# A change to a kernel

A Trainium2 kernel in raw Bass. Each change is traced through the code before it is run; then its result is given, and at the end why.

## The inputs

From the reference program:

~~~python
D_MODEL = 1024
BATCH = 1
SEQ = 256
DEPTH = 2
MEM_LEN = 256
CONV_DIM = 512
CONV_WIDTH = 3
MLA_HEADS = 8
QK_NOPE_DIM = 64
QK_ROPE_DIM = 32
V_HEAD_DIM = 64
Q_RANK = 384
KV_RANK = 256
ROPE_BASE = 10000.0
Q_BLOCK = 128
XATTN_HEADS = 4
XATTN_HEAD_DIM = D_MODEL // XATTN_HEADS
N_EXPERTS = 64
TOP_K = 8
N_GROUPS = 8
TOPK_GROUPS = 4
EXPERT_DIM = 256
SHARED_DIM = 256
ROUTE_SCALE = 2.5
LN_EPS = 1e-5
RMS_EPS = 1e-6
DEEPNORM_ALPHA = (2 * DEPTH) ** 0.25
DEEPNORM_BETA = (8 * DEPTH) ** -0.25
IN_SPLIT_SIZES = (CONV_DIM, CONV_DIM, CONV_DIM, Q_RANK, KV_RANK, QK_ROPE_DIM, D_MODEL, D_MODEL)
IN_DIM = 3 * CONV_DIM + Q_RANK + KV_RANK + QK_ROPE_DIM + 2 * D_MODEL
kernel_name = 'hybrid_conv_mla_memxattn_moe_deepnorm'
~~~

The reference program's inputs, by name, type and shape:

~~~text
x: float32 [1, 256, 1024]
mem: float32 [1, 256, 1024]
positions: int32 [1, 256]
w_in: float32 [2, 1024, 4256]
w_conv: float32 [2, 3, 1, 512]
w_conv_out: float32 [2, 512, 1024]
q_norm: float32 [2, 384]
w_uq: float32 [2, 384, 768]
kv_norm: float32 [2, 256]
w_uk: float32 [2, 256, 512]
w_uv: float32 [2, 256, 512]
w_attn_out: float32 [2, 512, 1024]
w_mix_out: float32 [2, 1024, 1024]
ln1_g: float32 [2, 1024]
ln1_b: float32 [2, 1024]
w_xq: float32 [2, 1024, 1024]
w_xk: float32 [2, 1024, 1024]
w_xv: float32 [2, 1024, 1024]
w_xo: float32 [2, 1024, 1024]
ln2_g: float32 [2, 1024]
ln2_b: float32 [2, 1024]
w_router: float32 [2, 1024, 64]
router_bias: float32 [2, 64]
w_gate: float32 [2, 64, 1024, 256]
w_up: float32 [2, 64, 1024, 256]
w_down: float32 [2, 64, 256, 1024]
ws_gate: float32 [2, 1024, 256]
ws_up: float32 [2, 1024, 256]
ws_down: float32 [2, 256, 1024]
ln3_g: float32 [2, 1024]
ln3_b: float32 [2, 1024]
~~~

## The kernel

This version passes the check below. Parts that the changes do not touch are left out, as marked.

~~~python
from contextlib import ExitStack
import numpy as np
import concourse.bass as bass
from concourse import mybir
ALU = mybir.AluOpType
ACT = mybir.ActivationFunctionType
AX_X = mybir.AxisListType.X
F32 = mybir.dt.float32
F32R = mybir.dt.float32r
I32 = mybir.dt.int32
P = 128
D_MODEL = 1024
SEQ = 256
DEPTH = 2
MEM_LEN = 256
# ... lines 16 to 28 left out
EXPERTS = 64
# ... lines 30 to 36 left out
ALPHA = (2 * DEPTH) ** 0.25
MLA_SCALE = QK ** -0.5
X_SCALE = X_DIM ** -0.5
TT = SEQ // P
KC = D_MODEL // P
BANK = 512
SLOT = KC * BANK
RING = 6
UNITS = 8
# ... lines 46 to 51 left out
PAIRS = EXPERTS // 2
BATCH = 4
BODY_PAIRS = 2 * BATCH
# ... lines 55 to 57 left out
PADDED = EXPERTS + 2 * BATCH
# ... lines 59 to 92 left out
PAR_BIAS = PAR_LN + 6 * KC
N_PAR = PAR_BIAS + EXPERTS
SMALL_LOADS = 1 + 3 * DEPTH
N_ROWS = DEPTH * PAR_LN
NORM_LOADS = 7
def build_trunk(nc, x, mem, positions, w_in, w_conv, w_conv_out, q_norm, w_uq, kv_norm, w_uk, w_uv,
                w_attn_out, w_mix_out, ln1_g, ln1_b, w_xq, w_xk, w_xv, w_xo, ln2_g, ln2_b,
                w_router, router_bias, w_gate, w_up, w_down, ws_gate, ws_up, ws_down, ln3_g, ln3_b, out):
    with ExitStack() as ctx:
        def sb(name, shape, dt=F32):
            return ctx.enter_context(nc.sbuf_tensor(name, shape, dt))
        def sem(name):
            return ctx.enter_context(nc.semaphore(name))
        ring = sb("ring", [P, RING, SLOT])
        memT = sb("memT", [P, KC, MEM_LEN])
        pos = sb("pos", [P, PADDED, TT])
        gates = sb("gates", [P, PADDED, TT])
# ... lines 110 to 120 stand in the diff
        rounds = sb("rounds", [1, DEPTH], I32)
        bodies = sb("bodies", [1, DEPTH + 1], I32)
        pos_i = sb("pos_i", [P, TT], I32)
        pos_f = small[:, 0:2]
        sumsq = small[:, 2:6]
        rstd = small[:, 6:10]
        row_max = small[:, 10:26].rearrange("p (h t) -> p h t", t=TT)
        row_sum = small[:, 26:42].rearrange("p (h t) -> p h t", t=TT)
        moments = small[:, 54:58]
        ln_rstd = small[:, 90:92]
        ln_shift = small[:, 92:94]
        group_score = small[:, 58:74]
        group_rank = small[:, 74:90]
        top8 = sb("top8", [P, TT, 8])
        gate_sum = sb("gate_sum", [P, TT])
        busiest = sb("busiest", [P, 4])
        bodies_f = sb("bodies_f", [1, 2])
        penalty = sb("penalty", [P, TT * GROUPS])
        stats = sb("stats", [P, TT, 12])
        minus_half = sb("minus_half", [P, 1])
        before_group = sb("before_group", [P, GROUPS * GROUPS])[:, :].rearrange("p (a b) -> p a b", a=GROUPS)
        inv_freq = sb("inv_freq", [P, HALF_ROPE])
        with (nc.sbuf_tensor("X", [P, TT, D_MODEL], F32) as X, nc.sbuf_tensor("XT", [P, KC, SEQ], F32) as XT,
              nc.sbuf_tensor("arena", [P, 20 * 1024], F32) as arena):
            pass
        out_hi = sb("out_hi", [P, D_MODEL], F32R)
        sel = sb("sel", [P, BATCH, 2, TT, SLOTS], F32R)
        sel_gate = sb("sel_gate", [P, BATCH, 2, TT, SLOTS])
        out_lo = sb("out_lo", [P, D_MODEL], F32R)
        selT = sb("selT", [P, 2, BATCH, P], F32R)
        sb("below_x", [P, 16 * 1024])
        x_lo = sb("x_lo", [P, TT, D_MODEL], F32R)
        x_hi = sb("x_hi", [P, TT, D_MODEL], F32R)
        K = 1024
        KEYS = 2 * K
        def view(at, *shape):
            n = int(np.prod(shape))
            v = arena[:, KEYS + at:KEYS + at + n]
            if len(shape) == 2:
                return v.rearrange("p (a b) -> p a b", a=shape[0])
            if len(shape) == 3:
                return v.rearrange("p (a b c) -> p a b c", a=shape[0], b=shape[1])
            return v
# ... lines 164 to 168 left out
        cqT = view(1280, Q_RANK // P, SEQ)
        ckvT = view(16 * K, KV_RANK // P, SEQ)
        kr = view(5 * K + 704, TT, ROPE)
        c_sb = view(6 * K, CONV_DIM // P, SEQ)
        u_pad = view(3 * K + 640, CONV_DIM // P, SEQ + 2)
        b_sb = view(4 * K + 704, CONV_DIM // P, SEQ)
        sgB = view(3 * K, KC, SEQ)
        q_cat = view(6 * K, TT, HEADS, QK)
        k_cat = view(6 * K + 1536, TT, HEADS, QK)
        S = view(6 * K, HEADS, 3 * P)
        yT = view(6 * K, KC, SEQ)
        qT = view(9 * K, HEADS, SEQ)
        kT = view(11 * K, HEADS, SEQ)
        V = view(13 * K, TT, HEADS * V_DIM)
        z = view(14 * K, CONV_DIM // P, SEQ)
        oT = view(15 * K, HEADS // 2, SEQ)
        sgA = view(16 * K, KC, SEQ)
        rope_t = view(11 * K, 4, TT * HEADS * HALF_ROPE)
        xkT = arena[:, 0:KEYS].rearrange("p (c m) -> p c m", c=KC)
        xkT_own = view(2 * K, KC // 2, MEM_LEN)
        xV_ahead = arena[:, 0:K].rearrange("p (t d) -> p t d", t=TT)
        xV = view(4 * K, TT, D_MODEL)
        xqT = view(6 * K, KC, SEQ)
        xS = view(8 * K, X_HEADS, TT * MEM_LEN)
        xpT = view(10 * K, X_HEADS, 2, SEQ)
        xoT = view(12 * K, KC, SEQ)
        def key_chunk(l, c):
            return xkT_own[:, c, :] if l > 0 and c < KC // 2 else xkT[:, c, :]
        def value_cols(l, m, h, c):
# ... lines 198 to 204 stand in the diff
        biased = view(3 * K + 128, TT, EXPERTS)
        masked = view(3 * K + 256, TT, EXPERTS)
        marked = view(3 * K + 384, TT, EXPERTS)
        chosen = view(3 * K + 512, TT, EXPERTS)
        weight = view(3 * K + 640, TT, EXPERTS)
        top2 = view(3 * K + 768, TT * GROUPS, 8)
        cmp_a = view(3 * K + 896, TT * GROUPS, GROUPS)
        cmp_b = view(4 * K, TT * GROUPS, GROUPS)
        ones = view(4 * K + 256, P)
        xg = view(2 * K, KC, BATCH, P)
        def gathered(b, c):
            return xg[:, c, :, :] if b == 0 else xg[:, c % 2::2, c // 2, :]
        def gathered_pair(b, c, k):
            return xg[:, c, k, :] if b == 0 else xg[:, 2 * k + c % 2, c // 2, :]
        ahead = view(6 * K, UNITS - RING, SLOT)
        unit = [ring[:, u, :] if u < RING else ahead[:, u - RING, :] for u in range(UNITS)] + [arena[:, 0:SLOT]]
        hid = hidden[:, 0:EXPERT_DIM]
        hidT = hidden[:, EXPERT_DIM:].rearrange("p (c s) -> p c s", c=2)
        gated = hidden[:, :].rearrange("p (k t) -> p k t", k=BATCH)
# ... lines 224 to 228 left out
        moe_sum = [ctx.enter_context(nc.psum_tensor(f"moe_sum{b}", [P, BANK], F32)) for b in range(4)]
# ... lines 230 to 250 left out
        dve_order = sem("dve_order")
# ... lines 252 to 286 left out
        gather_filled = [sem("gather_filled_a"), sem("gather_filled_b")]
        gather_ready = [sem("gather_ready_a"), sem("gather_ready_b")]
# ... lines 289 to 291 left out
        straight_done = sem("straight_done")
# ... lines 293 to 306 left out
            def take(ins, l, stage, i=0):
                b, k = job(stage, i)
                return tell(ins, taken[b], l * BANK_USES[b] + k)
# ... lines 310 to 322 left out
        def wait_taken(eng, l, stage, count=None, first=0):
            last = {}
            for i in range(first, JOBS[stage] if count is None else first + count):
# ... lines 326 to 329 left out
        def in_halves(q, j):
            return q < 3 if j == 0 else q >= BATCH if j is None else False
        def gathers_on(j):
            return j is not None and j < LONG_BODIES - 1
        def in_ring(l, n):
            return n % LONG if n < LONG_ENDS[l] else (n - LONG_ENDS[l]) % UNITS
        def order_of(l, j, m):
            n = j * 3 * BODY_PAIRS + m
            return n + AHEAD_UNITS if l < DEPTH - 1 and j >= AHEAD_AT else n
# ... lines 339 to 342 left out
        def place_of(l, m, j):
            if j is None:
# ... lines 345 to 347 left out
        def units_used(u, l, base, body, j):
            if u == UNITS:
                return l * (LONG_ENDS[0] // LONG)
            n = body * RING_USES - l if j is None else base * RING_USES
            return n + (l + 1) * DENSE_USES if u < RING else n + DEPTH
# ... lines 353 to 364 left out
        def _(sp):
# ... lines 366 to 376 left out
            def late_down(l):
                return l == DEPTH - 1
            def sources(name, l, s):
# ... lines 380 to 414 left out
                return [(down, layer_of(ws_down, l).rearrange("(k p) n -> p k n", p=P)),
                        (chunks(s, KC, EXPERTS, 2 * D_MODEL), layer_of(w_router, l).rearrange("(p k) n -> p k n", k=KC))]
# ... lines 417 to 441 left out
            def wait_unit_read(m, pairs, halves):
                q, part = divmod(m - UNITS, 3)
                if part == 2:
                    alone(sp, down_filled[1], snap(sp, pairs + (q + 1)))
                else:
                    split = q >= 0 and in_halves(q, None)
                    alone(sp, gate_up_done, snap(sp, halves + (2 * q + (part if split else 1) + 1)))
            def wait_place_read(l, n, base):
                last = max(i for i in range(n) if in_ring(l, i) == in_ring(l, n))
                for i in range(AHEAD_UNITS):
                    if l < DEPTH - 1 and last == ahead_order(i):
                        alone(sp, memory_filled, 2 * i + 2)
                        return
                if l < DEPTH - 1 and last > ahead_order(0):
                    last -= AHEAD_UNITS
                q, part = divmod(last, 3)
                if part == 2:
                    alone(sp, down_filled[1], snap(sp, (base + 1) * BODY_PAIRS + (q + 1)))
                else:
                    split = in_halves(q % BODY_PAIRS, q // BODY_PAIRS)
                    alone(sp, gate_up_done, snap(sp, (base + 1) * (2 * BODY_PAIRS) + (2 * q + (part if split else 1) + 1)))
            more, start = sp.alloc_register("sp_rounds"), sp.alloc_register("sp_start")
            base = 0
            for l in range(DEPTH):
                for n, name in enumerate(LOADS):
# ... lines 467 to 481 left out
                    if l == 0 and n == 0:
                        sp.dma_start(X[:, :, :], x2.rearrange("(t p) d -> p t d", p=P)).then_inc(x_loaded, 16)
                load_ln(l, ln2_g, ln2_b, 1)
                def load_unit(m, pair_first, j=None, experts=range(2)):
                    u, (q, part) = place_of(l, m, j)[0], divmod(m, 3)
                    for i in experts:
                        dst = unit[u][:, i * SLOT // 2:(i + 1) * SLOT // 2]
                        if part == 2:
                            dst = dst.rearrange("p (k n) -> p k n", k=2)
                            src = e_down[bass.ds(pair_first + i, 1)].rearrange("o p k d -> (o p) k d")
                        elif in_halves(q, j):
                            dst = dst.rearrange("p (e n) -> p e n", e=2)
                            src = (e_gate, e_up)[i][bass.ds(pair_first, 2), :, part * (KC // 2):(part + 1) * (KC // 2), :
                                                    ].rearrange("e p k f -> p e (k f)")
                        else:
                            dst = dst.rearrange("p (k n) -> p k n", k=KC)
                            src = (e_gate, e_up)[i][bass.ds(pair_first + part, 1)].rearrange("o p k f -> (o p) k f")
                        sp.dma_start(dst, src).then_inc(slot_loaded[u], 16)
                first = [l * EXPERTS + 2 * q for q in range(BODY_PAIRS)]
# ... lines 501 to 523 left out
                def load_body(body, pair_firsts):
                    pairs, halves = snap(sp, (body + 1) * BODY_PAIRS), snap(sp, (body + 1) * (2 * BODY_PAIRS))
                    for m in range(UNITS * RING_USES):
                        wait_unit_read(m, pairs, halves)
# ... lines 528 to 536 left out
                def firsts(i):
                    return [l * EXPERTS + i * (2 * BODY_PAIRS) + 2 * q for q in range(BODY_PAIRS)]
                for j in range(LONG_BODIES):
                    if j == AHEAD_AT and l < DEPTH - 1:
# ... lines 541 to 555 left out
                base = sp.value_load(bodies[0:1, l + 1:l + 2], min_val=BODIES * (l + 1), max_val=4 * BODIES * DEPTH)
            out_tiles = out.rearrange("o (t p) d -> p (o t) d", p=P)
            sp.wait_ge(layer_done, 1)
            sp.dma_start(out_tiles[:, 0, :], X[:, 0, :]).then_inc(out_stored, 16)
            for half in range(2):
                cols = slice(half * BANK, (half + 1) * BANK)
                sp.wait_ge(layer_done, half + 2)
                sp.dma_start(out_tiles[:, 1, cols], X[:, 1, cols]).then_inc(out_stored, 16)
            sp.wait_ge(out_stored, 48)
        @block.gpsimd
        def _(pool):
# ... lines 567 to 569 left out
            step(pool.memset(earlier[:, :], 0.0))
# ... lines 571 to 579 left out
            tell(pool.affine_select(out=earlier[:, :], in_=earlier[:, :], compare_op=ALU.is_ge, fill=1.0,
                                    base=0, pattern=[[-1, P]], channel_multiplier=1), consts_ready, 2)
            pool.wait_ge(x_loaded, 16)
            for j, w in enumerate((ln1_g, ln1_b, ln2_g, ln2_b, ln3_g, ln3_b)):
                pool.dma_start(par_all[:, :, PAR_LN + j * KC:PAR_LN + (j + 1) * KC],
                               w.rearrange("l (p k) -> p l k", k=KC)).then_inc(norm_loaded, 16)
            pool.dma_start(par_all[:, :, PAR_BIAS:], router_bias.partition_broadcast(P)).then_inc(norm_loaded, 16)
# ... lines 587 to 590 left out
            for l in range(DEPTH):
# ... lines 592 to 612 left out
                def apply_norm(which, t):
# ... lines 614 to 616 left out
                    step(pool.tensor_tensor(X[:, t, :], XN[:, t, :], gb[:, 0, :], ALU.mult))
                    settle()
                    ins = pool.tensor_tensor(X[:, t, :], X[:, t, :], gb[:, 1, :], ALU.add)
# ... lines 620 to 631 left out
                if l < DEPTH - 1:
# ... lines 633 to 636 left out
        def _(pe):
# ... lines 638 to 660 left out
            def accumulate(dst, pairs, arrived=None):
                for k, (a, b) in enumerate(pairs):
                    if arrived:
                        arrived(k)
                    mm = pe.matmul(dst, a, b, start=(k == 0), stop=(k == len(pairs) - 1))
# ... lines 666 to 683 left out
            for u in range(RING, UNITS):
                pe.sem_inc(slot_loaded[u], 32 * DEPTH)
# ... lines 686 to 719 left out
            def by_feature(l, stage, i, src, weights, at=0, arrived=None, count=2):
                w = open_job(l, stage, i)
                k = weights.shape[1]
                for m in range(count):
                    cols = slice(at + m * P, at + (m + 1) * P)
                    mm = accumulate(w[:, m * SEQ:(m + 1) * SEQ], [(weights[:, c, cols], src[:, c, :]) for c in range(k)],
# ... lines 726 to 733 left out
            for l in range(DEPTH):
# ... lines 735 to 747 left out
                for i in range(2):
                    own_keys(l, "xk0", s, i, first_weights if l == 0 and i == 0 else None)
                    if l == 0 and i == 0:
                        pe.wait_ge(small_loaded, SMALL_LOADS * 16)
                        pe.transpose(moe_sum[0][:, 0:N_ROWS], par_rows[0:N_ROWS, :], ident[0:N_ROWS, 0:N_ROWS]
# ... lines 753 to 796 left out
                for h in range(HEADS):
# ... lines 798 to 802 left out
                    mm = pe.matmul(w[:, P:3 * P], qT[0:QK, h, P:SEQ], kT[0:QK, h, :], start=True, stop=True)
# ... lines 804 to 819 left out
                for i in range(2):
# ... lines 821 to 823 left out
                    for pair in range(2):
                        for half in range(2):
                            h = 4 * i + 2 * pair + half
                            dst = w[half * V_DIM:(half + 1) * V_DIM, pair * SEQ:(pair + 1) * SEQ]
                            vh = slice(h * V_DIM, (h + 1) * V_DIM)
                            pe.matmul(dst, V[:, 0, vh], pT[:, h, 0:SEQ], start=True, stop=False)
                            mm = pe.matmul(dst[:, P:SEQ], V[:, 1, vh], pT[:, h, SEQ:3 * P], start=False, stop=True)
# ... lines 831 to 875 left out
                def attend(h):
                    wait_job(l, "xpT", h)
                    w = open_job(l, "xoT", h)
                    for c in range(2):
                        mm = accumulate(w[:, c * SEQ:(c + 1) * SEQ],
# ... lines 881 to 886 left out
                transpose_probs(2)
                attend(1)
                transpose_probs(3)
                attend(2)
                attend(3)
                def first_tile(k):
                    if k == 2:
                        transpose_tile(l, "xT2", 2, 0)
                for i in range(4):
                    s = wait_load(uses, f"xo{i % 2}")
                    by_token(l, "xo", i, i // 2, xoT, chunks(s, KC, BANK), BANK,
# ... lines 898 to 904 stand in the diff
                                      [(XT[:, c, t * P:(t + 1) * P],
                                        ring[:, s, 2 * D_MODEL + c * EXPERTS:2 * D_MODEL + c * EXPERTS + P])
                                       for c in range(KC)], tile_arrives(l, "xT2", t))
                slot = wait_load(uses, "shared")
                def share(t, w, part):
                    weights = chunks(slot, KC, EXPERT_DIM, (part // 2) * SLOT // 2)
                    cols = slice((part % 2) * P, (part % 2 + 1) * P)
                    return accumulate(w[:, part * P:(part + 1) * P],
                                      [(weights[:, c, cols], XT[:, c, t * P:(t + 1) * P]) for c in range(KC)])
                route(0)
                w = open_job(l, "shared", 0)
# ... lines 916 to 921 left out
                w = open_job(l, "shared", 1)
                for part in range(3):
                    share(1, w, part)
                pe.wait_ge(chosen_ready, l + 1)
                place = open_job(l, "place")
                both = chosen.rearrange("p t e -> p (t e)")
                pe.matmul(place[:, 0:2 * EXPERTS], earlier[:, :], both, start=True, stop=True)
                mm = pe.matmul(place[:, 2 * EXPERTS:4 * EXPERTS], ones, both, start=True, stop=True)
                close_job(mm, "place")
                close_job(share(1, w, 3), "shared", 1)
# ... lines 932 to 940 stand in the diff
                            for c in range(2):
                                mm = add_shared(t, half, c)
                    mm.then_inc(shared_down, 1)
                if l < DEPTH - 1:
                    add_all_shared()
                def gather(c, bank):
                    dst = work[bank][:, :].rearrange("p (k t s) -> p k t s", t=TT, s=SLOTS)
                    for t in range(TT):
                        src = sel[:, :, :, t, :].rearrange("p k e s -> p (k e) s")
                        for part in (x_hi, x_lo):
                            mm = pe.matmul(dst[:, :, t, :], part[:, t, c * P:(c + 1) * P], src,
                                           start=(part is x_hi), stop=(part is x_lo))
                    mm.then_inc(gather_filled[c % 2], 1)
                def transpose_gated(bank):
                    for k in range(BATCH):
# ... lines 956 to 960 left out
                    if last > seen.get(b, -1):
                        pe.wait_ge(taken[b], l * BANK_USES[b] + last)
                        seen[b] = last
                pe.wait_ge(ident_r_ready, 1)
                pe.wait_ge(x_split_ready, l * TT + TT)
                def gather_first(batch, between=None):
                    pe.wait_ge(sel_ready, snap(pe, batch + (l + 1)))
                    for c in range(KC):
                        if c >= 3:
                            pe.wait_ge(gather_ready[(c - 3) % 2], snap(pe, batch * (KC // 2) + ((c - 3) // 2 + 1)))
# ... lines 971 to 977 stand in the diff
                gather_first(snap(pe, base * 2))
                def add_input(i):
                    t, half = i // 2, i % 2
                    for part in (x_hi, x_lo):
# ... lines 982 to 1000 stand in the diff
                def expert_body(body, j=None):
                    loaded = [snap(pe, units_used(u, l, base, body, j) * 32) for u in (0, RING, UNITS)]
                    pairs = snap(pe, body * BODY_PAIRS)
                    batch = snap(pe, body * 2)
                    selections = snap(pe, body * 2 + l)
                    if j is None:
                        pe.wait_ge(gather_ready[0], snap(pe, batch * (KC // 2)))
                        pe.wait_ge(gated_ready, batch)
                        def finish_last():
                            scatter_straight(1, BATCH - 1, pairs)
                            scatter_crossed(1, BATCH - 1, pairs)
                        gather_first(batch, finish_last)
                    for q in range(BODY_PAIRS):
                        b, k = q // BATCH, q % BATCH
# ... lines 1015 to 1022 left out
                        for c in range(KC):
                            if halves and c == KC // 2:
                                arrived.append(wait_unit(3 * q + 1))
                            if k == 0:
                                pe.wait_ge(gather_ready[c % 2], (batch + b) * (KC // 2) + (c // 2 + 1))
                            for e in range(2):
                                if halves:
                                    w = arrived[c * 2 // KC].rearrange("p (w e k n) -> p w e k n", w=2, e=2, k=KC // 2
                                                                       )[:, :, e, c % (KC // 2), :]
                                else:
                                    w = arrived[e].rearrange("p (w k n) -> p w k n", w=2, k=KC)[:, :, c, :]
                                rows = slice(e * TT * SLOTS, (e + 1) * TT * SLOTS)
                                mm = pe.matmul(work[0][rows, :],
                                               gathered_pair(b, c, k)[:, rows],
# ... lines 1037 to 1048 stand in the diff
                            pe.wait_ge(gather_ready[0], (batch + (b + 1)) * (KC // 2) + k)
                            if k == 3:
                                pe.wait_ge(gated_ready, batch + (b + 2))
                            if l < DEPTH - 1 and j == AHEAD_AT and q == 0:
                                pe.wait_ge(memory_taken, 2 * AHEAD_UNITS)
                            gather(2 * k, 3)
                            gather(2 * k + 1, 2)
                        pe.wait_ge(hid_ready, pairs + (q + 1))
                        for c in range(2):
                            mm = pe.transpose(work[0][:, c * P:(c + 1) * P], hid[:, c::2], ident[:, :])
                        mm.then_inc(hidT_filled, 1)
                        if scatters:
                            scatter_crossed((b - (k == 0)) % 2, (k - 1) % BATCH, pairs + q)
                        pe.wait_ge(hidT_ready, pairs + (q + 1))
# ... lines 1063 to 1080 left out
                def memory_ahead():
                    weights = []
                    for i in range(AHEAD_UNITS):
                        u, n = in_ring(l, ahead_order(i)), uses_of(l, ahead_order(i))
                        credit = DENSE_USES if u < RING else DEPTH
                        pe.wait_ge(slot_loaded[u], (credit + n) * 32)
                        weights.append(unit[u].rearrange("p (k n) -> p k n", k=KC))
                        for part in range(2):
                            bank = (0, 3)[part]
                            if i == 0 and bank == 3:
                                pe.wait_ge(gather_ready[0], (base + AHEAD_AT) * 2 * (KC // 2) + KC // 2)
                            if i == 1:
                                pe.wait_ge(memory_taken, part + 1)
                            if i == 0:
                                for m in range(2):
                                    cols = slice((2 * part + m) * P, (2 * part + m + 1) * P)
                                    mm = accumulate(work[bank][:, m * SEQ:(m + 1) * SEQ],
                                                    [(weights[0][:, c, cols], memT[:, c, :]) for c in range(KC)])
                            else:
                                mm = accumulate(work[bank][:, :],
                                                [(memT[:, c, part * P:(part + 1) * P], weights[1][:, c, :])
# ... lines 1102 to 1104 left out
                for j in range(LONG_BODIES):
                    if j == AHEAD_AT and l < DEPTH - 1:
# ... lines 1107 to 1116 left out
                done = pe.value_load(bodies[0:1, l + 1:l + 2], min_val=BODIES * (l + 1), max_val=4 * BODIES * DEPTH)
                scatter_straight(1, BATCH - 1, done * BODY_PAIRS)
                scatter_crossed(1, BATCH - 1, done * BODY_PAIRS)
        @block.scalar
        def _(act):
# ... lines 1122 to 1124 left out
            for at, w in ((PAR_Q, q_norm), (PAR_KV, kv_norm), (PAR_CONV, w_conv.rearrange("l w o d -> l (w o d)"))):
                v = w.rearrange("l (c p) -> l c p", p=P)
                for n in range(DEPTH):
# ... lines 1128 to 1137 left out
            def norm_transposed(l, stage, which):
                for i in (0, 2):
                    w = wait_filled(act, l, stage, i)
                    for c in range(2):
                        k = PAR_LN + 2 * which * KC + 2 * i + c
                        ins = act.activation(XT[:, 2 * i + c, :], w[:, c * SEQ:(c + 1) * SEQ], ACT.Identity,
                                             scale=par[:, k:k + 1], bias=par[:, k + KC:k + KC + 1])
# ... lines 1145 to 1147 left out
            def tile_transposed(l, stage, which, t):
                w = wait_filled(act, l, stage, 2 * t)
                for c in range(KC // 2):
                    k = PAR_LN + 2 * which * KC + c
                    ins = act.activation(XT[:, c, t * P:(t + 1) * P], w[:, c * P:(c + 1) * P], ACT.Identity,
                                         scale=par[:, k:k + 1], bias=par[:, k + KC:k + KC + 1])
# ... lines 1154 to 1156 left out
            def normalize(l, which, tiles=range(TT)):
                for t in tiles:
                    act.wait_ge(ln_shift_ready, l * 6 + (2 * which + t + 1))
                    if which == 2:
                        for half in range(2):
                            act.activation(XN[:, t, half * BANK:(half + 1) * BANK], moe_sum[2 * t + half][:, :],
# ... lines 1163 to 1165 left out
                    act.activation(XN[:, t, 0:BANK], X[:, t, 0:BANK], ACT.Identity, scale=ln_rstd[:, t:t + 1],
# ... lines 1167 to 1178 left out
            for l in range(DEPTH):
# ... lines 1180 to 1214 left out
                def exps(g):
                    act.wait_ge(max_ready, l * 2 + (g + 1))
                    for h in range(4 * g, 4 * g + 4):
                        for t, cols in ((0, slice(0, P)), (1, slice(P, 3 * P))):
                            ins = act.activation(S[:, h, cols], S[:, h, cols], ACT.Exp, scale=MLA_SCALE,
# ... lines 1220 to 1243 left out
                for h in range(X_HEADS):
                    act.wait_ge(xmax_ready, l * X_HEADS + (h + 1))
                    w = wait_filled(act, l, "xscores", h)
                    for t in range(TT):
                        cols = slice(t * MEM_LEN, (t + 1) * MEM_LEN)
                        ins = act.activation(xS[:, h, cols], w[:, cols], ACT.Exp, scale=X_SCALE,
# ... lines 1250 to 1260 left out
                def round_input(t):
                    act.copy(by_chunk(x_hi, t), in_chunks(X, t)).then_inc(x_hi_ready, 1)
# ... lines 1263 to 1269 left out
                take(act.activation(score, w[:, 0:TT * P].rearrange("p (t e) -> p t e", t=TT)[:, :, 0:EXPERTS], ACT.Sigmoid),
                     l, "router")
                for t in range(TT):
                    if t == 1:
                        act.wait_ge(ln_applied, l * 3 + 3)
                        round_input(1)
                    w = wait_filled(act, l, "shared", t)
                    act.activation(shared_act[:, :, t * P:(t + 1) * P], w[:, 0:2 * P].rearrange("p (m t) -> p m t", m=2),
                                   ACT.Silu).then_inc(shared_act_ready, 1)
                def take_gather(b, c, bank, count):
                    act.wait_ge(gather_filled[c % 2], count)
                    act.copy(gathered(b, c), work[bank][:, :].rearrange("p (k n) -> p k n", k=BATCH)
                             ).then_inc(gather_ready[c % 2], 1)
                def take_gated(bank, count):
                    act.wait_ge(gated_filled, count)
                    act.copy(gated, work[bank][:, :].rearrange("p (k t) -> p k t", k=BATCH)).then_inc(gated_ready, 1)
# ... lines 1286 to 1292 stand in the diff
                def expert_body(body, j):
                    pairs = snap(act, body * BODY_PAIRS)
                    halves = snap(act, body * (2 * BODY_PAIRS))
                    batch = snap(act, body * 2)
                    if j is None:
                        gather_first(batch)
                    for q in range(BODY_PAIRS):
                        b, k = q // BATCH, q % BATCH
                        early = b == 0 or gathers_on(j)
                        act.wait_ge(gate_up_done, halves + 2 * (BODY_PAIRS + q + 1))
                        if k == 3 and early:
# ... lines 1304 to 1309 left out
                        for half in range(2):
                            act.wait_ge(down_filled[half], pairs + (q + 1 + BODY_PAIRS * half))
                            act.copy(out_hi[:, half * BANK:(half + 1) * BANK], work[1 + half][:, :]
# ... lines 1313 to 1318 left out
                if l < DEPTH - 1:
# ... lines 1320 to 1337 left out
                done = act.value_load(bodies[0:1, l + 1:l + 2], min_val=BODIES * (l + 1), max_val=4 * BODIES * DEPTH)
                normalize(l, 2, range(TT) if l < DEPTH - 1 else (1,))
                restart()
        @block.vector
        def _(dve):
# ... lines 1343 to 1352 left out
            step(dve.memset(par[:, PAR_LN + 4 * KC:PAR_LN + 5 * KC], 1.0))
            step(dve.memset(par[:, PAR_LN + 5 * KC:PAR_LN + 6 * KC], 0.0))
            dve.wait_ge(x_loaded, 16)
            for t in range(TT):
                for half in range(2):
                    cols = slice(half * BANK, (half + 1) * BANK)
                    dve.tensor_copy(XN[:, t, cols], X[:, t, cols]).then_inc(norm_ready[half], 1)
# ... lines 1360 to 1362 left out
            step(dve.tensor_copy(par_all[:, :, 0:PAR_LN], moe_sum[0][:, 0:N_ROWS].rearrange("p (l n) -> p l n", l=DEPTH)))
# ... lines 1364 to 1387 left out
            def add_and_normalize(l, stage, which, between=None):
# ... lines 1389 to 1394 left out
                for t in range(TT):
                    for half in range(2):
                        if between and t == 1 and half == 1:
                            between()
                        cols = slice(half * BANK, (half + 1) * BANK)
                        if stage:
                            w = wait_filled(dve, l, stage, 2 * t + half)
                            take(dve.scalar_tensor_tensor(out=X[:, t, cols], in0=X[:, t, cols], scalar=ALPHA,
# ... lines 1403 to 1405 left out
                        step(dve.bn_stats(stats[:, t, 6 * half:6 * half + 6],
                                          X[:, t, cols] if stage else moe_sum[2 * t + half][:, :]))
# ... lines 1408 to 1410 left out
                    tell(dve.tensor_scalar(moments[:, 2 * t + 1:2 * t + 2], moments[:, 2 * t + 1:2 * t + 2],
                                           LN_EPS if stage else LN_EPS / ALPHA ** 2, None, ALU.add), moments_ready,
                         l * 6 + (2 * which + t + 1))
                    if stage:
                        shift(t)
                        tell(dve.tensor_scalar(XN[:, t, BANK:], X[:, t, BANK:], moments[:, 2 * t:2 * t + 1],
# ... lines 1417 to 1420 left out
                if l < DEPTH - 1:
# ... lines 1422 to 1426 left out
                for half in range(2):
                    cols = slice(half * BANK, (half + 1) * BANK)
                    step(dve.scalar_tensor_tensor(out=centred[:, cols], in0=moe_sum[half][:, :],
                                                  scalar=moments[:, 0:1], in1=gb[:, 0, cols],
# ... lines 1431 to 1434 left out
                tell(dve.scalar_tensor_tensor(out=X[:, 0, :], in0=centred, scalar=ln_rstd[:, 0:1],
                                              in1=gb[:, 1, :], op0=ALU.mult, op1=ALU.add), layer_done, 1)
                for half in range(2):
                    cols = slice(half * BANK, (half + 1) * BANK)
                    dve.wait_ge(norm_ready[half], l * 6 + 7)
                    step(dve.tensor_tensor(X[:, 1, cols], XN[:, 1, cols], gb[:, 0, cols], ALU.mult))
                settle()
                for half in range(2):
                    cols = slice(half * BANK, (half + 1) * BANK)
                    tell(dve.tensor_tensor(X[:, 1, cols], X[:, 1, cols], gb[:, 1, cols], ALU.add), layer_done, half + 2)
            def norm_transposed(l, stage, which):
                for i in (1, 3):
                    w = wait_filled(dve, l, stage, i)
                    for c in range(2):
                        k = PAR_LN + 2 * which * KC + 2 * i + c
                        ins = dve.tensor_scalar(XT[:, 2 * i + c, :], w[:, c * SEQ:(c + 1) * SEQ],
                                                par[:, k:k + 1], par[:, k + KC:k + KC + 1], ALU.mult, ALU.add)
# ... lines 1452 to 1454 left out
            def tile_transposed(l, stage, which, t):
                w = wait_filled(dve, l, stage, 2 * t + 1)
                for j in range(KC // 2):
                    c = KC // 2 + j
                    k = PAR_LN + 2 * which * KC + c
                    ins = dve.tensor_scalar(XT[:, c, t * P:(t + 1) * P], w[:, j * P:(j + 1) * P],
                                            par[:, k:k + 1], par[:, k + KC:k + KC + 1], ALU.mult, ALU.add)
# ... lines 1462 to 1466 left out
            for l in range(DEPTH):
                base = done
                then(dve.tensor_copy(par[:, 0:PAR_LN], par_all[:, bass.ds(l, 1), 0:PAR_LN].rearrange("p o n -> p (o n)")))
# ... lines 1470 to 1486 left out
                for i, chunks_of in enumerate(([(cqT, 0), (cqT, 1)], [(cqT, 2)], [(ckvT, 0), (ckvT, 1)])):
                    w = wait_filled(dve, l, "rankT", i)
                    for j, (dst, c) in enumerate(chunks_of):
                        g = (PAR_Q if dst is cqT else PAR_KV) + c
                        ins = dve.tensor_scalar(dst[:, c, :], w[:, j * SEQ:(j + 1) * SEQ], par[:, g:g + 1], None,
                                                ALU.mult)
                    take(ins, l, "rankT", i)
                for k in range(CONV_WIDTH):
                    for c in range(CONV_DIM // P):
                        g = PAR_CONV + k * (CONV_DIM // P) + c
                        if k == 0:
                            step(dve.tensor_scalar(z[:, c, :], u_pad[:, c, 0:SEQ], par[:, g:g + 1], None, ALU.mult))
                        else:
                            step(dve.scalar_tensor_tensor(out=z[:, c, :], in0=u_pad[:, c, k:k + SEQ], scalar=par[:, g:g + 1],
# ... lines 1501 to 1542 left out
                step(dve.tensor_copy(par[:, PAR_LN:], par_all[:, bass.ds(l, 1), PAR_LN:].rearrange("p o n -> p (o n)")))
# ... lines 1544 to 1608 left out
                tile_transposed(l, "xT2", 1, 1)
                def split(t):
                    dve.wait_ge(x_hi_ready, l * TT + (t + 1))
                    dve.tensor_tensor(by_chunk(x_lo, t), in_chunks(X, t), by_chunk(x_hi, t).bitcast(F32),
                                      ALU.subtract).then_inc(x_split_ready, 1)
                step(dve.memset(ones, 1.0))
                split(0)
                wait_taken(dve, l, "router")
                bias = par[:, PAR_BIAS:PAR_BIAS + EXPERTS].unsqueeze(1).to_broadcast([P, TT, EXPERTS])
                then(dve.tensor_tensor(biased, score, bias, ALU.add))
                for t in range(TT):
# ... lines 1620 to 1631 stand in the diff
                share(0)
                for t in range(TT):
                    gs = group_score[:, t * GROUPS:(t + 1) * GROUPS]
                    other = gs.unsqueeze(1).to_broadcast([P, GROUPS, GROUPS])
                    own = gs.unsqueeze(2).to_broadcast([P, GROUPS, GROUPS])
                    rows = slice(t * GROUPS, (t + 1) * GROUPS)
                    step(dve.tensor_tensor(cmp_a[:, rows, :], other, own, ALU.is_gt))
                    then(dve.tensor_tensor(cmp_b[:, rows, :], other, own, ALU.is_equal))
                    then(dve.tensor_tensor(cmp_b[:, rows, :], cmp_b[:, rows, :], before_group, ALU.mult))
                    then(dve.tensor_tensor(cmp_a[:, rows, :], cmp_a[:, rows, :], cmp_b[:, rows, :], ALU.add))
                then(dve.tensor_reduce(group_rank, cmp_a, AX_X, ALU.add))
                then(dve.tensor_scalar(penalty[:, :], group_rank, TOP_GROUPS - 0.5, MASKED, ALU.is_gt, ALU.mult))
                then(dve.tensor_tensor(masked.rearrange("p t (g e) -> p (t g) e", g=GROUPS),
                                       biased.rearrange("p t (g e) -> p (t g) e", g=GROUPS),
                                       penalty[:, :].unsqueeze(2).to_broadcast([P, TT * GROUPS, EXPERTS // GROUPS]),
# ... lines 1647 to 1651 left out
                tell(dve.tensor_scalar(chosen, marked, TAKEN, None, ALU.is_equal), chosen_ready, l + 1)
# ... lines 1653 to 1656 left out
                then(dve.tensor_scalar(pos_t[:, :, 0:EXPERTS], chosen, -FAR, FAR, ALU.mult, ALU.add))
                step(dve.tensor_tensor(pos_t[:, :, 0:EXPERTS], pos_t[:, :, 0:EXPERTS],
                                       w[:, 0:TT * EXPERTS].rearrange("p (t e) -> p t e", t=TT), ALU.add))
                take(dve.tensor_reduce(busiest[:, 0:1], w[:, TT * EXPERTS:2 * TT * EXPERTS], AX_X, ALU.max), l, "place")
                settle()
                def build_sel(first):
                    dve.tensor_tensor(
                        sel[:, :, :, :, :].rearrange("p k e t s -> p (k e t) s"),
                        pos[:, first, :].rearrange("p e t -> p (e t)").unsqueeze(2).to_broadcast([P, 2 * BATCH * TT, SLOTS]),
                        iota[:, :].unsqueeze(1).to_broadcast([P, 2 * BATCH * TT, SLOTS]), ALU.is_equal
                    ).then_inc(sel_ready, 1)
                def build_gated(first, count):
                    alone(dve, sel_ready, count)
                    dve.tensor_tensor(
                        sel_gate[:, :, :, :, :].rearrange("p k e t s -> p (k e t) s"),
                        sel[:, :, :, :, :].rearrange("p k e t s -> p (k e t) s").bitcast(F32),
                        gates[:, first, :].rearrange("p e t -> p (e t)").unsqueeze(2).to_broadcast([P, 2 * BATCH * TT, SLOTS]),
# ... lines 1674 to 1678 left out
                def take_gather(b, c, bank, count):
                    dve.wait_ge(gather_filled[1], count)
                    dve.tensor_copy(gathered(b, c), work[bank][:, :].rearrange("p (k n) -> p k n", k=BATCH)
                                    ).then_inc(gather_ready[1], 1)
                build_sel(slice(0, 2 * BATCH))
                share(1)
                step(dve.tensor_scalar(pos[:, EXPERTS:PADDED, :], pos[:, 0:2 * BATCH, :], -float(SLOTS), None, ALU.add))
                then(dve.tensor_tensor(weight, score, chosen, ALU.mult))
                then(dve.tensor_reduce(gate_sum[:, :], weight, AX_X, ALU.add))
                then(dve.reciprocal(gate_sum[:, :], gate_sum[:, :]))
                then(dve.tensor_scalar(gate_sum[:, :], gate_sum[:, :], ROUTE_SCALE / ALPHA, None, ALU.mult))
                gates_t = gates[:, :, :].rearrange("p e t -> p t e")
                then(dve.tensor_tensor(gates_t[:, :, 0:EXPERTS], weight,
                                       gate_sum[:, :].unsqueeze(2).to_broadcast([P, TT, EXPERTS]), ALU.mult))
                then(dve.tensor_copy(gates[:, EXPERTS:PADDED, :], gates[:, 0:2 * BATCH, :]))
                build_gated(slice(0, 2 * BATCH), snap(dve, base * 2 + (l + 1)))
# ... lines 1695 to 1701 stand in the diff
                for n in range(2, P // SLOTS):
                    then(dve.tensor_scalar(busiest[:, 2:3], busiest[:, 0:1], float(n * SLOTS), None, ALU.is_gt))
                    then(dve.tensor_tensor(busiest[:, 1:2], busiest[:, 1:2], busiest[:, 2:3], ALU.add))
                step(dve.tensor_copy(rounds[:, l:l + 1], busiest[0:1, 1:2]))
                then(dve.tensor_copy(bodies_f[:, 0:1], bodies[:, l:l + 1]))
                then(dve.scalar_tensor_tensor(out=bodies_f[:, 1:2], in0=busiest[0:1, 1:2], scalar=float(BODIES),
                                              in1=bodies_f[:, 0:1], op0=ALU.mult, op1=ALU.add))
                tell(dve.tensor_copy(bodies[:, l + 1:l + 2], bodies_f[:, 1:2]), routing_ready, l + 1)
                restart()
                def expert_body(body, i, j):
                    pairs = snap(dve, body * BODY_PAIRS)
                    batch = snap(dve, body * 2)
                    selections = snap(dve, body * 2 + l)
                    upcoming = [bass.ds(i * (4 * BATCH) + (b + 1) * 2 * BATCH, 2 * BATCH) for b in range(2)]
                    if j is None:
                        upcoming = [bass.ds(dve.snap(i * (4 * BATCH) + (b + 1) * 2 * BATCH, min_val=0,
                                                     max_val=PADDED - 2 * BATCH), 2 * BATCH) for b in range(2)]
                        gather_first(batch)
                    for q in range(BODY_PAIRS):
                        b, k = q // BATCH, q % BATCH
# ... lines 1722 to 1726 left out
                        dve.wait_ge(silu_ready, pairs + (q + 1))
# ... lines 1728 to 1730 left out
                        dve.wait_ge(hidT_filled, pairs + (q + 1))
# ... lines 1732 to 1735 left out
                        for half in range(2):
                            cols = slice(half * BANK, (half + 1) * BANK)
                            dve.wait_ge(hi_ready[half], pairs + (q + 1))
                            dve.tensor_tensor(out_lo[:, cols], work[1 + half][:, :], out_hi[:, cols].bitcast(F32),
# ... lines 1740 to 1756 left out
                done = dve.value_load(bodies[0:1, l + 1:l + 2], min_val=BODIES * (l + 1), max_val=4 * BODIES * DEPTH)
# ... lines 1758 to 1778 left out
~~~

## The check

Each version is built for the chip and then run in the instruction-level simulator with its race detector on. The run must end, and the outputs must be finite and agree with the reference within bounds. A version can fail by a data race, a semaphore race, a deadlock, NaN or inf, wrong values, a read of memory that it has not written, or a refusal by the build. The simulator fills memory that was never written with NaN and refuses most reads of bytes that still belong to an earlier tile.

## Change 1, to the kernel above

~~~diff
--- before.py
+++ after.py
@@ -110,11 +110,12 @@
         hidden = sb("hidden", [P, 2 * EXPERT_DIM])
         slot_gate = sb("slot_gate", [P, 2, BATCH])
         ident = sb("ident", [P, P])
-        earlier = sb("earlier", [P, P])
+        tables = sb("tables", [P, (DEPTH + 1) * N_PAR + P])
+        par_all = tables[:, 0:DEPTH * N_PAR].rearrange("p (l n) -> p l n", l=DEPTH)
+        par = tables[:, DEPTH * N_PAR:(DEPTH + 1) * N_PAR]
+        earlier = tables[:, (DEPTH + 1) * N_PAR:]
         ident_r = sb("ident_r", [P, P], F32R)
         iota = sb("iota", [P, SLOTS])
-        par_all = sb("par_all", [P, DEPTH, N_PAR])
-        par = sb("par", [P, N_PAR])
         cos = sb("cos", [P, TT, HALF_ROPE])
         sin = sb("sin", [P, TT, HALF_ROPE])
         small = sb("small", [P, 96])
@@ -198,7 +199,7 @@
             at = h * X_DIM + c * P
             return xV_ahead[:, m, at - BANK:at - BANK + P] if l > 0 and at >= BANK else xV[:, m, at:at + P]
         centred = view(2 * K, D_MODEL)
-        sharedT_of = [view(5 * K + 512, 2, SEQ), X[:, 0, 0:2 * SEQ].rearrange("p (c t) -> p c t", c=2)]
+        sharedT_of = [view(5 * K + 512, 2, SEQ), tables[:, 0:2 * SEQ].rearrange("p (t c n) -> p c t n", t=TT, c=2)]
         w_down_late = memT[:, :, :].rearrange("p c m -> p (c m)").rearrange("p (k n) -> p k n", k=2)
         shared_act = view(2 * K + 512, 2, SEQ)
         score = view(3 * K, TT, EXPERTS)
@@ -898,7 +899,10 @@
                              arrived=in_order(l, "xoT") if i == 0 else first_tile if i == 3 else None)
                 s = wait_load(uses, "down_router")
                 w_down_sb = w_down_late if l == DEPTH - 1 else chunks(s, 2, D_MODEL)
-                sharedT = sharedT_of[l == DEPTH - 1]
+                def shared_cols(c, t):
+                    if l == DEPTH - 1:
+                        return sharedT_of[1][:, c, t, :]
+                    return sharedT_of[0][:, c, t * P:(t + 1) * P]
                 router = open_job(l, "router")
                 def route(t):
                     return accumulate(router[:, t * P:(t + 1) * P],
@@ -932,9 +936,9 @@
                 def add_shared(t, half, c):
                     if half == 0 and c == 0:
                         wait_job(l, "shared", t)
-                    return pe.matmul(moe_sum[2 * t + half][:, :], sharedT[:, c, t * P:(t + 1) * P],
+                    return pe.matmul(moe_sum[2 * t + half][:, :], shared_cols(c, t),
                                      w_down_sb[:, c, half * BANK:(half + 1) * BANK],
-                                     start=(c == 0), stop=False, skip_group_check=True)
+                                     start=(c == 0 and l < DEPTH - 1), stop=False, skip_group_check=True)
                 def add_all_shared():
                     for t in range(TT):
                         for half in range(2):
@@ -971,7 +975,7 @@
                         gather(c, FIRST_BANKS[c % 3])
                         if c == 0 and between:
                             between()
-                        if c == 1:
+                        if c == 4:
                             pe.wait_ge(sel_gate_ready, snap(pe, batch + (l + 1)))
                             transpose_gated(0)
                     pe.wait_ge(gated_ready, snap(pe, batch + 1))
@@ -982,19 +986,19 @@
                         rows = in_rows(part, t)[:, half * (BANK // KC):(half + 1) * (BANK // KC), :]
                         pe.matmul(moe_sum[i][:, :].rearrange("p (q c) -> p q c", c=KC), ident_r[:, :], rows,
                                   start=False, stop=False, skip_group_check=True)
-                def scatter(b, k, order):
+                def scatter(b, k, order, opens=False):
                     for part in (out_hi, out_lo):
                         for q, half in order:
                             rows = slice(q * SLOTS, (q + 1) * SLOTS)
                             mm = pe.matmul(moe_sum[2 * (q % TT) + half][:, :], selT[rows, b, k, :],
                                            part[rows, half * BANK:(half + 1) * BANK],
-                                           start=False, stop=False, skip_group_check=True)
+                                           start=(opens and part is out_hi), stop=False, skip_group_check=True)
                     return mm
-                def scatter_straight(b, k, pairs):
+                def scatter_straight(b, k, pairs, opens=False):
                     for half in range(2):
                         pe.wait_ge(hi_ready[half], pairs)
                         pe.wait_ge(lo_ready[half], pairs)
-                    scatter(b, k, ((0, 0), (1, 0), (2, 1), (3, 1))).then_inc(straight_done, 1)
+                    scatter(b, k, ((0, 0), (1, 0), (2, 1), (3, 1)), opens).then_inc(straight_done, 1)
                 def scatter_crossed(b, k, pairs):
                     pe.wait_ge(straight_done, pairs)
                     scatter(b, k, ((2, 0), (3, 0), (0, 1), (1, 1))).then_inc(scattered, 1)
@@ -1037,12 +1041,13 @@
                                                w, start=(c == 0), stop=(c == KC - 1))
                             if c % (KC // 2) == KC // 2 - 1:
                                 mm.then_inc(gate_up_done, 1)
-                        if l == DEPTH - 1 and j == 0 and q == 0:
-                            add_all_shared()
+                        if l == DEPTH - 1 and j == 1:
+                            add_shared(q // 4, q // 2 % 2, q % 2)
                         if scatters:
                             if k == 1:
                                 pe.wait_ge(selT_ready, batch + (b + 1))
-                            scatter_straight((b - (k == 0)) % 2, (k - 1) % BATCH, pairs + q)
+                            scatter_straight((b - (k == 0)) % 2, (k - 1) % BATCH, pairs + q,
+                                             l == DEPTH - 1 and j == 0 and q == 1)
                         if early:
                             if k == 0:
                                 pe.wait_ge(sel_ready, selections + (b + 2))
@@ -1286,7 +1291,7 @@
                 def gather_first(batch):
                     for c in range(0, KC, 2):
                         take_gather(0, c, FIRST_BANKS[c % 3], snap(act, batch * (KC // 2) + (c // 2 + 1)))
-                        if c == 0:
+                        if c == 2:
                             take_gated(0, snap(act, batch + 1))
                     act.wait_ge(selT_ready, snap(act, batch + 1))
                     act.wait_ge(slot_gate_ready, snap(act, batch + 1))
@@ -1620,12 +1625,12 @@
                     for g in range(GROUPS):
                         step(dve.max(top2[:, t * GROUPS + g, :], biased[:, t, g * 8:(g + 1) * 8]))
                 settle()
-                sharedT = sharedT_of[l == DEPTH - 1]
                 def share(t):
                     dve.wait_ge(shared_act_ready, l * TT + (t + 1))
                     w = wait_filled(dve, l, "shared", t)
                     cols = slice(t * P, (t + 1) * P)
-                    take(dve.scalar_tensor_tensor(out=sharedT[:, :, cols], in0=shared_act[:, :, cols], scalar=1.0 / ALPHA,
+                    out = sharedT_of[1][:, :, t, :] if l == DEPTH - 1 else sharedT_of[0][:, :, cols]
+                    take(dve.scalar_tensor_tensor(out=out, in0=shared_act[:, :, cols], scalar=1.0 / ALPHA,
                                                   in1=w[:, 2 * P:4 * P].rearrange("p (m t) -> p m t", m=2),
                                                   op0=ALU.mult, op1=ALU.mult), l, "shared", t)
                 then(dve.tensor_tensor(group_score, top2[:, :, 0], top2[:, :, 1], ALU.add))
@@ -1695,7 +1700,7 @@
                 def gather_first(batch):
                     for c in range(1, KC, 2):
                         take_gather(0, c, FIRST_BANKS[c % 3], snap(dve, batch * (KC // 2) + (c // 2 + 1)))
-                        if c == 1:
+                        if c == 3:
                             take_gated(0, snap(dve, batch + 1))
                 gather_first(snap(dve, base * 2))
                 then(dve.tensor_scalar(busiest[:, 1:2], busiest[:, 0:1], float(SLOTS), 1.0, ALU.is_gt, ALU.add))
~~~

### Trace

1. Hunks in order.
- SBUF: `earlier`, `par_all` and `par` become column ranges of one tensor `tables`.
- `sharedT_of[1]` moves from `X[:, 0, 0:512]` to `tables[:, 0:512]`, in order (t, c, n).
- PE: `shared_cols(c, t)` picks the operand.
- `add_shared` loses its start flag in the last layer.
- PE `gather_first`: `transpose_gated(0)` moves from after c=1 to after c=4.
- `scatter` and `scatter_straight` gain `opens`.
- The last layer's shared products move from (j=0, q=0), all eight, to j=1, one per q. `opens` is true at j=0, q=1.
- ACT `take_gated` moves from c=0 to c=2. DVE `share` writes through `out`. DVE `take_gated` moves from c=1 to c=3.

2. Layout of `tables`. `N_PAR = PAR_LN + 6*KC + 64`. The q_norm, kv_norm and conv columns number 3 + 2 + 3*4 = 17, which makes PAR_LN 17 if nothing else is there (its line is left out). N_PAR is then 129. `par_all` takes 0:258, `par` 258:387, `earlier` 387:515. The slice 0:512 fits within 515 columns, and (t c n) gives n=128. The columns used are the same in total as the three old tensors, so space does not grow.

3. Shapes. `sharedT_of[1][:, :, t, :]` is [P, 2, 128], the shape of `shared_act[:, :, cols]`. The matmul operand `[:, c, t, :]` is 128 contiguous fp32 columns across 128 partitions, legal as a stationary operand. `par_all[:, bass.ds(l, 1), 0:PAR_LN]` slices a 3-D view as before.

4. Does `share(0)` in l=1 destroy live parameters? It writes columns 0:256, all inside `par_all`. The printed readers of `par_all` are the two DVE copies into `par`. The second, `par_all[:, bass.ds(l, 1), PAR_LN:]`, stands before `tile_transposed(l, "xT2", 1, 1)`, on the same engine and wrapped in `step`; `settle()` and `then` steps lie between. No later layer exists. Nothing live is lost.

5. Does `share(1)` destroy `par` or `earlier`? It writes 256:512: the last two columns of `par_all`, all of `par`, and `earlier` columns 0 to 124.
- The bias columns of `par` are read by `biased`, on DVE, with a chain of `then` operations behind it.
- The norm columns are read by ACT and DVE into XT for xT2. PE's `share(1, w, part)` reads XT of tile 1, so it ran after them, and DVE waits on `wait_filled(dve, l, "shared", 1)`.
- `earlier` is read by `pe.matmul(place[:, 0:2 * EXPERTS], earlier[:, :], ...)`. DVE consumes "place" at `busiest` before `share(1)`, and `close_job(share(1, w, 3), "shared", 1)` is issued after the place matmuls. The Trainium skill's TensorE page says matmuls complete in program order, so this wait covers the read.
- Final normalisation takes `gb` and `ln_rstd`, not `par`.

6. Why was the shared work at j=0, q=0? X, XT and arena are released, then `out_hi` (1024), `sel` and `sel_gate` (512 each with SLOTS=32), `out_lo` (1024) and `selT` (1024) fill those 4096 columns. So `out_hi` lay over `X[:, 0, :]`, and the old sharedT had to be read before ACT's first `out_hi` copy. `tables` is aliased by none of these, so reading it at j=1 meets intact data. `w_down_late` is memT, and no printed line rewrites memT in the last layer.

7. Coverage at j=1: `add_shared(q // 4, q // 2 % 2, q % 2)`. q=0 gives (0,0,0), q=1 (0,0,1), q=2 (0,1,0), q=3 (0,1,1), q=4 (1,0,0), q=7 (1,1,1). All eight occur once. `wait_job` runs at q=0 and q=4, before each tile's other terms. With 32 pairs and 8 per body there are four bodies; if `LONG_BODIES` covers them all, j runs 0 to 3, so j=1 exists and is distinct from None.

8. Who opens the banks now? At j=0, q=1 the call is `scatter_straight(0, 0, pairs + 1, True)`. Its order (0,0),(1,0),(2,1),(3,1) maps through `2 * (q % TT) + half` to banks 0, 2, 1, 3. Each gets exactly one `start=True`, for `out_hi`; each covers 128 partitions by 512 columns, so the whole bank is overwritten. The `out_lo` pass repeats the same banks with start False and adds. The crossed scatter of pair 0 waits on `straight_done` and adds. No bank is opened twice.

9. Is anything added before q=1 that the open would erase? Scatters at j=0, q=0 would have no finished pair of this layer, and the old start flags at q=0 would also have preceded any such call. The calls of `add_input` are left out. If one sat at j=0, q=0 after the old shared sums, it would be erased now. The printed lines show none there; this stays an open point.

10. Row tiles: can a 128-row `add_shared` collide with a 32-row scatter into the same bank? The previous crossed scatter is followed by gate/up matmuls over all 128 rows. The next straight scatter needs row groups that the full-height matmul occupies, and the skill's PSUM warning concerns different row tiles of one tiling mode. A full-array matmul shares every row group with its neighbours. No conflict follows.

11. `shared_down`. Its increment is inside `add_all_shared`, now called only for l < DEPTH-1. A last-layer waiter would hang. The waiters are left out. In the last layer the weights live in memT rather than a ring slot, so the reuse this semaphore would protect has no printed instance there.

12. `gather_first`, l first trip, batch 0. PE: gather 0, 1, 2; gather 3 needs ready[0]>=1 (ACT c=0); gather 4 needs ready[1]>=1 (DVE c=1); then the transposes; gather 5 needs ready[0]>=2 (ACT c=2, before its `take_gated`); gather 6 needs ready[1]>=2 (DVE c=3, also before); gather 7 needs ready[0]>=3 (ACT c=4). ACT waits for `gated_filled` after c=2, which PE supplies after gather 4, needing of the gather copies only ACT c=0 and DVE c=1. DVE's own `take_gated` body is left out; whether it needs the transposes or `gated_ready`, both come without DVE c=5. No cycle forms.

13. Bank 0 during the move. `FIRST_BANKS` is left out. Three banks rotate; the old transposes into bank 0 had no wait on gathers 0 or 1, and gather 2 had no wait on `gated_ready`, so bank 0 fits none of the three entries. With banks 1 to 3 rotating, the later transposes touch no bank awaiting evacuation. For j=None, `between()` still runs at c=0, so the last scatter reads selT before the now later gate handling. `sel_gate_ready` is produced before DVE enters `gather_first`; its wait merely moves later.

14. Weighing. No fault closes on a printed line. The riskiest new access is `share(1)` over `par` and `earlier`, closed by the DVE wait for "shared" job 1, issued on PE after the place matmuls. The residual risks are a hidden `shared_down` wait in the last layer (hang) and a hidden early `add_input` (wrong values). The forecast is that the version passes.

Verdict before the run: it passes the check (chance of passing: 82 in 100).

### Result

The version failed with a data race.

~~~text
RaceCondition: Single-core race (core 0)
WRITE(arena) without proper synchronization with prior op READ(arena) which is DVE instruction #225, but this WRITE is only synchronized with DVE instructions through #223.
Prior Instruction I-10295 : DVE TensorTensor out=[dt.float32@arena_set+5760:[[20480, 128], [1, 128]]] in=[dt.float32@arena_set+5120:[[20480, 128], [1, 128]], dt.float32@arena_set+5632:[[20480, 128], [1, 128]]] op=AluOpType.mult  update:S[dve_order]++1
Current Instruction I-8712 : ACT TensorCopy wait:S[gather_filled_a]>=2 out=[dt.float32@arena_set+5120:[[20480, 128], [1, 512]]] in=[dt.float32@work2_set:[[512, 128], [1, 512]]]  update:S[gather_ready_a]++1
~~~

## Trying a fix

ACT's copy at arena 5120 is `take_gather(0, 2, ...)`: 2048 + 2K + 2*512 = 5120, 512 columns, waiting for `gather_filled_a` 2. DVE #225 is `weight = score * chosen`, out 5760, reading `score` at 5120 and `chosen` at 5632. Formerly PE passed `sel_gate_ready` after gather 1, before filling gather 2, and ACT held at `take_gated` before copying it. The moves to `c == 4` and `c == 2` removed both orders, so ACT may overwrite `score` first. ACT must see `build_gated`, which follows #225 through `then`, before c=2. A wait there keeps all three moves and leaves PE's gathers free. The same wait covers c=4 and c=6; DVE's own c=3, over `chosen` and `weight`, follows `build_gated` already.

~~~diff
--- before.py
+++ after.py
@@ -1291,4 +1291,6 @@
                 def gather_first(batch):
                     for c in range(0, KC, 2):
+                        if c == 2:
+                            act.wait_ge(sel_gate_ready, snap(act, batch + (l + 1)))
                         take_gather(0, c, FIRST_BANKS[c % 3], snap(act, batch * (KC // 2) + (c // 2 + 1)))
                         if c == 2:
~~~

The wait uses PE's count, `batch + (l + 1)`, which DVE formerly had to reach before PE issued gather 2, so it needs nothing from ACT's c=2 copy and closes no cycle. Further increments come from DVE after the counted ones. It adds no memory, one snapped value per call. The remaining risk is a fault that the race hid: a left-out `add_input` before the opening scatter, or a last-layer waiter on `shared_down`. A pass is more likely than not. Chance of passing: 73 in 100.

The patched version passed the check.

The pass bears out that ACT's c=2 copy needed an order behind the read of `score`; waiting for `build_gated` supplies it, a few DVE steps later than that read. ACT's copies at c=4 and c=6 already had such an order through `take_gated`, since PE's transposes stand behind `sel_gate_ready`. The patch cures the fault and keeps the change's moves. It gives up the overlap of ACT's c=2 copy with the gate work, and repeats the wait in every `j is None` call. That `build_gated` raises `sel_gate_ready`, and how later increments are ordered, rests on left-out lines. The patched version was not run on a chip.

## Why change 1 failed

The deciding rule is in the Trainium skill's architecture page: engines run in parallel, ordered only by semaphores. Before the change, ACT's `take_gated` after c=0 needed PE's transposes, and these stood behind `sel_gate_ready`. So every later ACT gather copy followed the `score` read, though no line named `score`. In the failing version PE reaches gather 2 from `sel_ready` and, in layer 0, `add_all_shared`. Both `build_sel` and `share(1)` precede `weight`. On a chip `score` could be overwritten before its read, giving wrong gates.

The trace in hindsight. Step 12 ran exactly these loops but asked only about a cycle, and step 13 asked about PSUM bank 0 and the read of `selT`. Its remark that the `sel_gate_ready` wait "merely moves later" assumed that the wait ordered nothing but `sel_gate`. No step listed what ACT's c=2 copy overwrites, though `xg = view(2 * K, KC, BATCH, P)` and `score = view(3 * K, TT, EXPERTS)` are both printed.

Step 14's "No fault closes on a printed line" is false, and so is its choice of `share(1)` over `par` and `earlier` as the riskiest access. Step 7's "before each tile's other terms" holds only among the shared products: step 8 has scatters opening those banks at j=0. That is harmless, since the shared products add. Its "j runs 0 to 3" rests on `LONG_BODIES`, whose value is not printed. Step 10 infers in part from row groups rather than from a stated rule. The open points on `shared_down` and `add_input` did not make the patched version fail.

To carry over. When a wait is moved later in an engine's loop, list the reads and writes, on every engine that the wait held back, that can now run ahead of it. Compute their addresses against every aliased view, and find which other edge orders them after the last conflicting access.
